# A change to a kernel

A Trainium2 kernel in raw Bass. Each change is traced through the code before it is run; then its result is given, and at the end why.

## The inputs

From the reference program:

~~~python
D_MODEL = 1024
BATCH = 1
SEQ = 256
DEPTH = 2
HEAD_DIM = 64
FOX_HEADS = 8
SB_HEADS = 8
DIFF_HEADS = 4
DIFF_VDIM = 2 * HEAD_DIM
FOX_WIDTH = FOX_HEADS * HEAD_DIM
SB_WIDTH = SB_HEADS * HEAD_DIM
DIFF_QK_WIDTH = DIFF_HEADS * 2 * HEAD_DIM
DIFF_V_WIDTH = DIFF_HEADS * DIFF_VDIM
BRANCH_WIDTH = 512
N_BRANCHES = 3
Q_BLOCK = 128
FFN_DIM = 3584
N_EXPERTS = 8
TOP_K = 2
RMS_EPS = 1e-6
ALIBI_MAX_BIAS = 8.0
N_DENSE = (DEPTH + 1) // 2
N_MOE = DEPTH // 2
SPLIT_SIZES = (FOX_WIDTH, FOX_WIDTH, FOX_WIDTH, FOX_HEADS,
               SB_WIDTH, SB_WIDTH, SB_WIDTH,
               DIFF_QK_WIDTH, DIFF_QK_WIDTH, DIFF_V_WIDTH,
               N_BRANCHES * D_MODEL)
IN_DIM = sum(SPLIT_SIZES)
kernel_name = 'hybrid_fox_stickbreak_diffattn_moe_block'
_drawn_inputs = setup_inputs
def setup_inputs(seed: int = 0) -> dict:
    key = jax.random.key(seed)
    ks = jax.random.split(key, 20)
    f32 = jnp.float32
    def nrm(k, shape, s):
        return jax.random.normal(k, shape, f32) * s
    return {
        'x': nrm(ks[0], (BATCH, SEQ, D_MODEL), 1.0),
        'c': nrm(ks[1], (BATCH, D_MODEL), 1.0),
        'w_ada': nrm(ks[2], (DEPTH, 2, D_MODEL, 3 * D_MODEL), D_MODEL ** -0.5),
        'b_ada': nrm(ks[3], (DEPTH, 2, 3 * D_MODEL), 0.01),
        'norm_g': 1.0 + nrm(ks[4], (DEPTH, 4, D_MODEL), 0.02),
        'w_in': nrm(ks[5], (DEPTH, D_MODEL, IN_DIM), D_MODEL ** -0.5),
        'fox_f_bias': 2.0 + nrm(ks[6], (DEPTH, FOX_HEADS), 0.5),
        'diff_lambda': nrm(ks[7], (DEPTH, 4, HEAD_DIM), 0.1),
        'diff_subln_g': 1.0 + nrm(ks[8], (DEPTH, DIFF_VDIM), 0.02),
        'w_branch': nrm(ks[9], (DEPTH, N_BRANCHES, BRANCH_WIDTH, D_MODEL), BRANCH_WIDTH ** -0.5),
        'w_out': nrm(ks[10], (DEPTH, D_MODEL, D_MODEL), D_MODEL ** -0.5),
        'ffn_w_gate': nrm(ks[11], (N_DENSE, D_MODEL, FFN_DIM), D_MODEL ** -0.5),
        'ffn_w_up': nrm(ks[12], (N_DENSE, D_MODEL, FFN_DIM), D_MODEL ** -0.5),
        'ffn_w_down': nrm(ks[13], (N_DENSE, FFN_DIM, D_MODEL), FFN_DIM ** -0.5),
        'moe_router': nrm(ks[14], (N_MOE, D_MODEL, N_EXPERTS), D_MODEL ** -0.5),
        'moe_w_gate': nrm(ks[15], (N_MOE, N_EXPERTS, D_MODEL, FFN_DIM), D_MODEL ** -0.5),
        'moe_w_up': nrm(ks[16], (N_MOE, N_EXPERTS, D_MODEL, FFN_DIM), D_MODEL ** -0.5),
        'moe_w_down': nrm(ks[17], (N_MOE, N_EXPERTS, FFN_DIM, D_MODEL), FFN_DIM ** -0.5),
    }
def setup_inputs(seed=0):
    import zlib
    import numpy as np
    out = dict(_drawn_inputs(seed))
    spreads = {}
    factors = {}
    for name, (base, spread) in spreads.items():
        noise = np.random.default_rng([zlib.crc32(name.encode()), seed]).standard_normal(out[name].shape)
        drawn = base * np.exp(spread * noise) if base else spread * noise
        out[name] = __import__('jax').numpy.asarray(drawn.astype(out[name].dtype))
    for name, factor in factors.items():
        out[name] = (out[name] * factor).astype(out[name].dtype)
    return out
~~~

## The kernel

This version passes the check below. Parts that the changes do not touch are left out, as marked.

~~~python
import math
from contextlib import ExitStack
import concourse.bass as bass
from concourse import mybir
F32 = mybir.dt.float32
F32R = mybir.dt.float32r
I32 = mybir.dt.int32
ACT = mybir.ActivationFunctionType
ALU = mybir.AluOpType
AX = mybir.AxisListType
P = 128
D = 1024
SEQ = 256
TILES = SEQ // P
KC = D // P
HEAD = 64
NE = 8
FFN = 3584
NB = 512
UC = 2
FB = FFN // NB
HALF = D // NB
FOX, SB, DIFF = range(3)
# ... lines 24 to 26 left out
RAW = 6
SPLIT = 4
# ... lines 29 to 39 left out
MAX_OVER = 3
WIDE = 1024
UNIT = UC * WIDE
MOE_RAW = 6
FT = 4
# ... lines 45 to 48 left out
MOE_SIZE = [UNIT // 2 if f == FT - 1 else UNIT for _, f in MOE_ORDER for _ in range(4)]
# ... lines 50 to 60 left out
UNITS = []
for _j, (_kind, _n, _c) in enumerate(JOBS[:-2]):
    _k = 4 if _kind == "br" else KC
    UNITS += [(_j, c, c == 0, c + UC == _k) for c in range(0, _k, UC)]
for _lo in (0, 4):
# ... lines 66 to 81 stand in the diff
        late = HEADS[k][0] == DIFF
        ev += [(at, "scores", k), (at + 1, "exp", k), (at + 3 + late, "probsT", k), (at + 5 + late, "values", k)]
        if late:
            ev.append((at + 2, "combine", k))
        elif HEADS[k][0] == FOX:
            ev.append((at + 2, "norm", k))
# ... lines 88 to 95 stand in the diff
    order = {"evac": 0, "gates": 0, "merge": 0, "values": 2, "probsT": 3, "oT": 4, "pair": 6, "scores": 6}
# ... lines 97 to 104 stand in the diff
ADA_MIX = {0: [(1, 1), (1, 0), (0, 2), (1, 2)], 1: [(3, 1), (3, 0), (2, 2), (3, 2)]}
MIX_PIECES = 4 * KC
# ... lines 107 to 111 left out
def build(nc, x, c, w_ada, b_ada, norm_g, w_in, fox_f_bias, diff_lambda, diff_subln_g, w_branch,
# ... lines 113 to 115 left out
    with ctx:
        def sb(name, shape, dt=F32, into=ctx):
            line = LINE if name in FED_TO_PE else ALIGN
            gap = -(-(-nc.sbuf_base // 32) * 32) % line
            if gap:
                into.enter_context(nc.sbuf_tensor(f"before_{name}", [P, gap // 4], F32))
            return into.enter_context(nc.sbuf_tensor(name, shape, dt))
        def sem(name):
            return ctx.enter_context(nc.semaphore(name))
# ... lines 125 to 127 left out
        hT_hi = sb("hT_hi", [P, KC, SEQ], F32R, into=token_stack)
        hT_lo = sb("hT_lo", [P, KC, SEQ], F32R, into=token_stack)
# ... lines 130 to 139 left out
        ada_sum = sb("ada_sum", [P, 4, D])
        ada_bias = sb("ada_bias", [P, D])
        mod_col = sb("mod_col", [P, 2, KC])
        g_col = sb("g_col", [P, KC, 4])
        diag = sb("diag", [P, TILES, P])
        full = sb("full", [P, 2, UC, SEQ])
# ... lines 146 to 148 left out
        g_post = sb("g_post", [P, D])
        c_col = sb("c_col", [P, KC])
        c_silu = sb("c_silu", [P, KC])
        ident = sb("ident", [P, P])
        ident_r = sb("ident_r", [P, P], F32R)
        ones = sb("ones", [P, P])
# ... lines 155 to 165 left out
        mix = ExitStack()
# ... lines 167 to 172 left out
        probsT = sb("probsT", [P, 2, 3 * P], into=mix)
        soft = sb("soft", [P, 2, 3 * P], into=mix)
        stay = sb("stay", [P, 3 * P], into=mix)
        tail = sb("tail", [P, 3 * P], into=mix)
# ... lines 177 to 202 stand in the diff
        start_stack.close()
        spare_stack = ExitStack()
# ... lines 205 to 233 left out
        own_sel = sb("own_sel", [P, TILES, P], F32R, into=moe_stack)
        expert_f = sb("expert_f", [P, 16], into=moe_stack)
# ... lines 236 to 241 stand in the diff
        out_rows = nc.dram_tensor("out_rows", [(NE + MAX_OVER) * P, D], F32, kind="Internal").ap()
        BLANK = ([(slot_rows, b) for b in range(NE + MAX_OVER + 1)]
                 + [(out_rows, NE - 1 + j) for j in range(MAX_OVER + 1)])
        ps = ctx.enter_context(nc.psum_tensor("ps", [P, 8, NB], F32))
        psT = ps[:, 6]
        psO = ps[:, 7]
        raw_landed = [sem(f"raw_landed{i}") for i in range(RAW)]
        moe_landed = [sem(f"moe_landed{i}") for i in range(MOE_RAW)]
# ... lines 250 to 262 stand in the diff
        hT_filled, hT_half, hT_ready = sem("hT_filled"), sem("hT_half"), sem("hT_ready")
# ... lines 264 to 292 left out
        full_by_act, full_by_dve = sem("full_by_act"), sem("full_by_dve")
# ... lines 294 to 303 left out
        MIX_AT = [0, MIX_UNITS + PASS_UNITS]
# ... lines 305 to 346 left out
        def moe_w(i):
            s = i % SPLIT
            pair = (hi_wide[:, s], lo_wide[:, s]) if s < SPLIT // 2 else (
                w_hi_more[:, s - SPLIT // 2], w_lo_more[:, s - SPLIT // 2])
            return [w[:, 0:MOE_SIZE[i]] for w in pair]
        def moe_steps(f, pas):
            return pas * FT + (FB + f)
# ... lines 354 to 360 stand in the diff
            elif kind == "out":
                w, at = w_out[layer], NB * col
            elif kind == "gl":
                w, at = w_in[layer], W_OFF["gl"] + n * D + NB * col
# ... lines 365 to 371 stand in the diff
        def y_block(s, i, t):
            c = i if s % 2 else 1 - i
# ... lines 374 to 379 stand in the diff
            bank = ([[6, 7, 0, 2], [1, 3, 6, 7]] if s == 1 else [[4, 5, 6, 7], [2, 3, 4, 5]])[t][b]
            return ps[:, bank, 0:SEQ].rearrange("p (c k) -> p c k", k=P)
# ... lines 382 to 406 left out
        def by_tile(hT, c0=0, nc_=KC):
            return hT[:, c0:c0 + nc_, :].rearrange("p c (t k) -> p t c k", t=TILES)
        def ada_rows(s):
            return w_ada[s // 2, s % 2].rearrange("(p k) n -> k p n", k=KC)
# ... lines 411 to 418 left out
        def _(sp):
            def load_unit(u, src):
# ... lines 421 to 423 left out
                sp.dma_start(slot, src).then_inc(raw_landed[s], 16)
            def load_piece(p, s, part, c0):
# ... lines 426 to 428 left out
                row = w[c0] if isinstance(c0, int) else w[bass.ds(c0, 1)].rearrange("o p n -> p (o n)")
                sp.dma_start(ada_piece[:, p[0] % ADA], row[:, part * D:(part + 1) * D]
                             ).then_inc(ada_landed[p[0] % ADA], 16)
            def load_bias(k, s, part):
                sp.wait_ge(bias_used, k)
                sp.dma_start(ada_bias[0:1, :], b_ada[s // 2, s % 2:s % 2 + 1, part * D:(part + 1) * D]
                             ).then_inc(bias_landed, 16)
            def load_g(s):
# ... lines 437 to 452 stand in the diff
                                     ).then_inc(small_landed, 16)
                        sp.dma_start(dl[:], diff_lambda[layer:layer + 1].partition_broadcast(P)
                                     ).then_inc(small_landed, 16)
                        sp.dma_start(subln[:], diff_subln_g[layer:layer + 1, :].partition_broadcast(P)
# ... lines 457 to 463 stand in the diff
                        if p % KC == 0:
                            load_bias(BIAS0[2 * layer] + p // KC, s, part)
# ... lines 466 to 473 stand in the diff
            def ffn(u0, w_gate, w_up, w_down):
                def wide(at, step, w, cols):
                    for k in range(4):
                        load_unit((u0 + at + k, step), chunks(w)[:, UC * k:UC * (k + 1), cols])
                def down(at, step, f):
                    rows = w_down.rearrange("(f r) n -> f r n", r=NB)
                    rows = rows[f] if isinstance(f, int) else rows[bass.ds(f, 1)].rearrange("o r n -> (o r) n")
# ... lines 481 to 518 left out
            def moe(pas, e, begun=0):
                first = isinstance(pas, int) and pas == 0
                for i in range(begun, MOE_UNITS):
# ... lines 522 to 525 left out
                    src = moe_source(i, e)
                    sp.dma_start(moe_raw(i).rearrange("p (c n) -> p c n", n=src.shape[2]), src
                                 ).then_inc(moe_landed[i % MOE_RAW], 16)
                    if i == 12 and not first:
                        sp.wait_ge(out_copied, pas)
                        sp.wait_ge(rows_zeroed, 16 * len(BLANK))
# ... lines 532 to 537 left out
                    if i == 20:
                        if not first:
                            sp.wait_ge(out_stored, pas * 16)
# ... lines 541 to 548 stand in the diff
                    for part, tile in enumerate((ada_bias, g_post)):
                        sp.dma_start(tile[0:1, :], b_ada[0, 0:1, part * D:(part + 1) * D]).then_inc(bias_landed, 16)
# ... lines 551 to 558 left out
            for i in range(MOE_RAW // 2):
                src = moe_source(i, 0)
# ... lines 561 to 579 left out
        def _(pool):
# ... lines 581 to 586 left out
            own(nc.gpsimd.affine_select(out=ident[:], in_=ident[:], compare_op=ALU.not_equal, fill=1.0,
                                        base=0, pattern=[[-1, P]], channel_multiplier=1))
            own(nc.gpsimd.affine_select(out=tri[:], in_=ones[:], compare_op=ALU.is_ge, fill=0.0,
                                        base=0, pattern=[[1, P]], channel_multiplier=-1))
            nc.gpsimd.affine_select(out=tri_strict[:], in_=ones[:], compare_op=ALU.is_gt, fill=0.0,
                                    base=0, pattern=[[1, P]], channel_multiplier=-1).then_inc(consts_ready, 1)
# ... lines 593 to 600 stand in the diff
                own(nc.gpsimd.memset(cum[:], 0.0))
                own(nc.gpsimd.memset(key_rows[:], 1.0))
                own(nc.gpsimd.affine_select(out=key_rows[:], in_=key_rows[:], compare_op=ALU.is_ge, fill=0.0,
                                            base=-16, pattern=[[0, 1]], channel_multiplier=1))
                own(nc.gpsimd.affine_select(out=key_rows[:], in_=key_rows[:], compare_op=ALU.is_ge, fill=0.0,
                                            base=31, pattern=[[0, 1]], channel_multiplier=-1))
# ... lines 607 to 647 left out
        def _(pe):
# ... lines 649 to 715 left out
            def of(hi, lo):
                return lambda t, c: (hi[:, c, t * P:(t + 1) * P], lo[:, c, t * P:(t + 1) * P])
# ... lines 718 to 732 left out
            ada_rows_summed = ada_sum.rearrange("p a n -> p (a n)")
            def column_sum(s, i, tile, part, blocks=range(KC)):
                for k in blocks:
# ... lines 736 to 744 stand in the diff
                    last = mm(ps[:, 0, (KC + k) * 4:(KC + k + 1) * 4], g_pre[:, k * P:(k + 1) * P], ident[:, 0:4],
                              start=True, stop=True)
                last.then_inc(g_turned, 1)
            def on_zeros(bank, n):
                for _ in range(n):
                    mm(ps[:, bank], zero_r[:, 0:P], zero_r[:], start=True, stop=True)
# ... lines 751 to 769 left out
            def mixer(layer):
# ... lines 771 to 911 left out
                def diff_values(k):
                    hd = HEADS[k][1]
                    pe.wait_ge(t_read, uses0 + T_AT[("probsT", k)] + 1)
                    pe.wait_ge(o_ready, heads0 + k)
                    if hd == 0:
                        pe.wait_ge(job_read, job_reads(layer, 3 * DIFF))
                    for b in range(TILES):
                        o = diff_out(k, b)
                        for s in range(b + 1):
# ... lines 921 to 932 stand in the diff
                            event(ev.pop(0))
                        continue
                    if i == MIX_UNITS - 4:
                        pe.wait_ge(mT_ready, 2 * layer + 2)
                        event(ev.pop(0))
# ... lines 938 to 948 stand in the diff
                                pe.wait_ge(job_read, job_reads(layer, before))
                        if j in (9, 10):
                            pe.wait_ge(scale_ready, 2 * (2 * layer + 1) + j - 8)
                        if kind == "br" and n == DIFF:
                            pe.wait_ge(t_read, uses0 + T_AT[("oT", 1)] + 1)
                        elif kind == "br":
                            pe.wait_ge(o_ready, heads0 + 8 * (n + 1))
                    if kind == "out" and opens:
                        pe.wait_ge(mT_ready, 2 * layer + 1)
# ... lines 958 to 965 stand in the diff
                            event(ev.pop(0))
                    banks = [ps[:, b0], ps[:, b0 + 1]]
                    if kind in "qk":
                        turned_unit((MIX_AT[layer] + i, 0), banks, c0, opens, closes, half_way)
# ... lines 970 to 973 left out
            def ffn(u0):
                tiles = range(TILES)
                gates = [ps[:, 4 + t] for t in tiles]
# ... lines 977 to 1097 left out
            def add_last():
                for t in range(TILES):
# ... lines 1100 to 1104 left out
                    for b in range(HALF):
                        pe.wait_ge(last_lo, b + 1)
                        cols = slice(WIDE + b * NB, WIDE + (b + 1) * NB)
# ... lines 1108 to 1118 left out
            pe.wait_ge(consts_ready, 1)
            pe.wait_ge(rows_blank, 1)
# ... lines 1121 to 1133 stand in the diff
            def turn_raw(t):
                pe.wait_ge(gate_ready, 3)
                pe.wait_ge(x_ready, 5 + t)
                for k in range(KC):
                    last = nc.tensor.transpose(raw_x(t, k // 4)[:, k % 4], xs[:, t, k * P:(k + 1) * P], ident[:])
                    if k % 4 == 3:
                        last.then_inc(hT_filled, 1)
            def logits(t, half):
                pe.wait_ge(hT_ready, raw_left(t, half) + 1)
# ... lines 1143 to 1172 left out
        def _(act):
# ... lines 1174 to 1182 left out
            def split_to(n):
                while done[0] < n:
                    split((done[0], 0))
                    done[0] += 1
# ... lines 1187 to 1205 left out
            def square_rows(s, t):
                if s:
                    act.wait_ge(x_ready, 2 * (s - 1) + t + 1)
                elif t == 0:
                    act.wait_ge(x_landed, 16)
                own(go(mod_junk[:], xs[:, t], ACT.Square, accum_out=stat[:, 10 + t:11 + t]))
                own(go(stat[:, 12 + t:13 + t], stat[:, 10 + t:11 + t], ACT.Ln, bias=eps_col[:, 0:1],
                       scale=1.0 / D))
                go(stat[:, 14 + t:15 + t], stat[:, 12 + t:13 + t], ACT.Exp, scale=-0.5).then_inc(rstd_ready, 1)
# ... lines 1215 to 1260 left out
            def last_close():
                for t in range(TILES):
                    for b in range(HALF):
# ... lines 1264 to 1266 left out
                        act.sem_inc(block_squared, 1)
                        if b == 0:
                            own(go(stat[:, 4 + t:5 + t], stat[:, 2 * t:2 * t + 1], ACT.Identity,
                                   bias=eps_col[:, 0:1], scale=1.0 / D))
                    own(go(stat[:, 6 + t:7 + t], stat[:, 2 * t + 1:2 * t + 2], ACT.Ln, bias=stat[:, 4 + t:5 + t],
                           scale=1.0 / D))
# ... lines 1273 to 1297 stand in the diff
            def mixer(layer):
# ... lines 1299 to 1305 stand in the diff
                        act.wait_ge(small_landed, 64 * (layer + 1))
                        go(wff_split[:, :, 0], wff[:], ACT.Copy).then_inc(wff_half, 1)
                    elif what == "ff":
                        act.wait_ge(t_filled, uses0 + T_AT[e[1:]] + 1)
                        act.wait_ge(gates_blank, layer + 1)
                        go(cumT[0:16, :], psT[0:16, 0:SEQ], ACT.Copy).then_inc(t_read, 1)
                    elif what == "consts":
# ... lines 1313 to 1316 left out
                        go(mask_r[:], maskf.rearrange("p (m k) -> p m k", m=2), ACT.Copy).then_inc(mask_ready, 1)
                    elif what == "logf":
# ... lines 1319 to 1321 left out
                        go(fgate[:, 2], fgate[:, 1], ACT.Ln, bias=one_col[:, 0:1]).then_inc(fsoft_ready, 1)
                    elif what == "lam":
                        act.wait_ge(lam_a, layer + 1)
                        go(lam[:, 2:4], lam[:, 0:2], ACT.Exp).then_inc(lam_b, 1)
                    elif what == "cumT":
                        act.wait_ge(t_filled, uses0 + T_AT[e[1:]] + 1)
                        go(cumT[:], psT[:, 0:SEQ], ACT.Copy).then_inc(t_read, 1)
                    elif what == "evac":
# ... lines 1330 to 1336 stand in the diff
                            go(values_in[:, n % 2], src, ACT.Copy).then_inc(job_read, 1)
                        else:
                            go(qkT[:, n % 2, "qk".index(kind)].rearrange("p (a c) k -> p a (c k)", a=2), src, ACT.Copy,
                               scale=HEAD ** -0.5 if kind == "q" else 1.0).then_inc(job_read, 1)
# ... lines 1341 to 1348 left out
                    elif what == "exp":
                        k = e[2]
                        branch = HEADS[k][0]
                        before = k - 1 if branch == DIFF else k - 2
# ... lines 1353 to 1384 left out
                    elif what == "gates":
                        _, _, n, col = e
# ... lines 1387 to 1390 left out
                        go(staged[:], ps[:, pair(j):pair(j) + 2], ACT.Sigmoid).then_inc(job_read, 1)
                    elif what == "mergedT":
                        half = e[2]
                        act.wait_ge(mT_filled, 2 * layer + half + 1)
                        dst = by_tile(hT_hi, 4 * half, 4)
                        for t in range(TILES):
# ... lines 1397 to 1403 stand in the diff
            def ffn(u0):
                gates, ups = ps[:, 4:6], ps[:, 6:8]
                def silu(f, at, step):
                    act.wait_ge(unit_used, place((u0 + at, step)))
                    if not isinstance(f, int):
                        act.wait_ge(act_done, f)
                    go(gate_s[:], gates, ACT.Silu).then_inc(silu_done, 1)
# ... lines 1411 to 1429 left out
            def moe(pas, last_one=False):
# ... lines 1431 to 1500 left out
                go(xg_hi[:], xg_full, ACT.Copy).then_inc(xg_half, 1)
                splits(46, 48)
            def result(n):
                act.wait_ge(unit_used, n * MOE_UNITS + FFN_AT[1])
                act.wait_ge(out_free, n)
                go(half_rows(e_out), ps[:, 0:2], ACT.Copy).then_inc(out_copied, 1)
            act.wait_ge(c_landed, 16)
            go(c_silu[:], c_col[:], ACT.Silu).then_inc(c_ready, 1)
# ... lines 1509 to 1515 stand in the diff
            ffn(FFN_AT[0])
# ... lines 1517 to 1523 left out
            for t in range(TILES):
                go(h[:, t], xs[:, t], ACT.Copy, scale=stat[:, 14 + t:15 + t]).then_inc(xhat_ready, 1)
# ... lines 1526 to 1550 left out
        def _(dve):
# ... lines 1552 to 1560 left out
            def split_to(n):
                while done[0] < n:
                    split((done[0], 0))
                    done[0] += 1
# ... lines 1565 to 1583 left out
            def scale(s, i):
                dve.wait_ge(mod_summed, 2 * s + i + 1)
                sums = ps[:, sums_bank(s, i), i * KC:(i + 1) * KC]
                if i == 0:
                    stt(mod_col[:, 0], sums, 1.0, g_col[:, :, s], ALU.add, ALU.mult).then_inc(scale_ready, 1)
                else:
                    copy(mod_col[:, 1], sums).then_inc(scale_ready, 1)
# ... lines 1591 to 1664 left out
            def last_close():
                dve.wait_ge(gate_ready, 4)
                def scaled(t, b):
                    cols = slice(b * NB, (b + 1) * NB)
                    own(tt(h[:, t, cols], ps[:, 4 + 2 * t + b], mod_gate[:, cols], ALU.mult))
                for t in range(TILES):
                    for b in range(HALF):
                        dve.wait_ge(block_squared, 2 * t + b + 1)
# ... lines 1673 to 1693 stand in the diff
                heads0, uses0 = NH * layer, NT * layer
                base = MIX_AT[layer]
                def event(e):
# ... lines 1697 to 1701 left out
                    elif what == "ffback":
                        dve.wait_ge(t_filled, uses0 + T_AT[e[1:]] + 1)
                        tt(fgate[:, 0], psT[:, 0:16].rearrange("p (t n) -> p t n", t=TILES),
                           f_bias[:].unsqueeze(1).to_broadcast([P, TILES, 8]), ALU.add).then_inc(fpre_ready, 1)
# ... lines 1706 to 1799 left out
                    elif what == "merge":
# ... lines 1801 to 1807 stand in the diff
                            tt(dst, br, staged[:], ALU.mult).then_inc(merged_ready, 1)
                        else:
                            own(tt(staged[:], br, staged[:], ALU.mult))
                            tt(dst, dst, staged[:], ALU.add).then_inc(merged_ready, 1)
# ... lines 1812 to 1817 left out
                    elif what == "mergedT":
                        half = e[2]
                        dve.wait_ge(mT_half, 2 * layer + half + 1)
                        for t in range(TILES):
                            last = tt(by_tile(hT_lo, 4 * half, 4)[:, t],
                                      ps[:, 4 + 2 * half + t].rearrange("p (c k) -> p c k", k=P),
                                      by_tile(hT_hi, 4 * half, 4)[:, t].bitcast(F32), ALU.subtract)
                        last.then_inc(mT_ready, 1)
                limit = base + MIX_UNITS
# ... lines 1827 to 1833 stand in the diff
                        s, part = ADA_MIX[layer][p // KC]
# ... lines 1835 to 1837 left out
            def ffn(u0):
# ... lines 1839 to 1842 left out
                def product(f, at, step):
                    dve.wait_ge(silu_done, f + 1)
                    dve.wait_ge(unit_used, place((u0 + at, step)))
# ... lines 1846 to 2019 left out
            def rows_of_slots():
# ... lines 2021 to 2032 left out
                copy(row_i[:], row_f[:]).then_inc(row_ready, 1)
            def last_result():
                for b in range(HALF):
                    cols = slice(WIDE + b * NB, WIDE + (b + 1) * NB)
# ... lines 2037 to 2042 left out
            dve.sem_inc(rows_blank, 1)
# ... lines 2044 to 2069 stand in the diff
            done[0] = FFN_AT[0] + PASS_UNITS
            seam(1, MIX_AT[1])
# ... lines 2072 to 2080 left out
            last.then_inc(full_by_dve, 1)
# ... lines 2082 to 2099 left out
def kernel(**inputs):
# ... lines 2101 to 2106 left out
    for name in _INS:
        a = _np.ascontiguousarray(inputs[name])
        arrays[f"in_{name}_dram"] = a
        args.append(nc.dram_tensor(f"in_{name}_dram", a.shape, _mybir.dt.from_np(a.dtype), kind="ExternalInput").ap())
    for i, (shape, dtype) in enumerate(_OUTS):
        dt = _mybir.dt.from_np(_np.dtype(dtype))
        args.append(nc.dram_tensor(f"out_{i}_dram", shape, dt, kind="ExternalOutput").ap())
# ... lines 2114 to 2116 left out
~~~

## The check

Each version is built for the chip and then run in the instruction-level simulator with its race detector on. The run must end, and the outputs must be finite and agree with the reference within bounds. A version can fail by a data race, a semaphore race, a deadlock, NaN or inf, wrong values, a read of memory that it has not written, or a refusal by the build. The simulator fills memory that was never written with NaN and refuses most reads of bytes that still belong to an earlier tile. The race detector takes semaphore waits and drains, with what follows from them, as order. Queue order serves between TensorE's matmuls and transposes, except in the row-tile case below; on another engine it does not order a compute instruction's write after an earlier compute instruction's read, whatever the distance. It also counts as data races, when nothing orders them, two engines on one PSUM bank and 32-partition quadrant, reads included; two matmuls from different row tiles of one tiling mode into one bank and quadrant; and two Pool instructions in which different Q7 cores both read or both write the same 16 partitions, the cores being counted from each operand's start partition. A wait on an engine's compute instruction covers its earlier compute instructions. Most reads of SBUF or PSUM bytes last written under another tensor's name are refused, padding included.

## Change 1, to the kernel above

~~~diff
--- before.py
+++ after.py
@@ -66,16 +66,23 @@
     for _c in range(HALF):
         UNITS += [(len(JOBS) - 2 + _c, c, c == 0, c + UC == KC) for c in (_lo, _lo + UC)]
 assert len(UNITS) == MIX_UNITS
-JOB_END = {u[0]: i for i, u in enumerate(UNITS)}
+FIRST_UNITS = 12
+EARLY = [u for lo in (0, KC // 2) for u in UNITS[:FIRST_UNITS] if lo <= u[1] < lo + KC // 2]
+UNITS = [EARLY + UNITS[FIRST_UNITS:], UNITS]
+JOB_END = [{u[0]: i for i, u in enumerate(units)} for units in UNITS]
 HEADS = [(FOX, h) for h in range(8)] + [(SB, h) for h in range(8)] + [(DIFF, h) for h in range(4)]
 PAIR_AT = [13, 16, 19, 22] + [26, 29, 32, 35]
 SCORE_AT = [at + half for at in PAIR_AT for half in range(2)] + [39, 42, 45, 48]
-def mixer_events():
-    ev = [(0, "wff"), (3, "ff"), (3.5, "ffback"), (4, "logf"), (4, "lam"), (5, "lam2"), (6, "consts"),
-          (7, "cum"), (10, "cumT")]
+def mixer_events(layer):
+    if layer:
+        ev = [(0, "wff"), (3, "ff"), (3.5, "ffback"), (4, "logf"), (4, "lam"), (5, "lam2"), (6, "consts"),
+              (7, "cum"), (10, "cumT")]
+    else:
+        ev = [(5, "wff"), (6.5, "ff"), (7, "ffback"), (8, "logf"), (8, "lam"), (8, "lam2"), (9, "consts"),
+              (9.5, "cum"), (10.5, "cumT")]
     for n in range(3):
-        e = 12 * n
-        ev += [(e + (4 if n == 2 else 3), "evac", 3 * n), (e + 7, "evac", 3 * n + 1), (e + 11, "evac", 3 * n + 2)]
+        for j in range(3 * n, 3 * n + 3):
+            ev.append((JOB_END[layer][j] + (j == 3 * DIFF), "evac", j))
     for pair, at in enumerate(PAIR_AT):
         ev.append((at, "pair", 2 * pair))
     for k, at in enumerate(SCORE_AT):
@@ -88,8 +95,8 @@
     ev += [(55, "diffnorm"), (56, "diffscale"), (60, "oT", 0), (62, "oT", 1)]
     for n in range(3):
         for c in range(HALF):
-            ev.append((JOB_END[9 + 4 * n + 2 * c], "gates", n, c))
-            ev.append((JOB_END[9 + 4 * n + 2 * c + 1], "merge", n, c))
+            ev.append((JOB_END[layer][9 + 4 * n + 2 * c], "gates", n, c))
+            ev.append((JOB_END[layer][9 + 4 * n + 2 * c + 1], "merge", n, c))
     ev += [(69, "mergedT", 0), (73, "mergedT", 1)]
     ev += [(at + part / 2, "mod", i, part) for i, at in enumerate(MOD_AT) for part in range(KC // UC)]
     ev.append((GATE_AT, "gate"))
@@ -97,8 +104,10 @@
     return sorted(ev, key=lambda x: (x[0], 2.5 if x[1:] == ("evac", 6) else order.get(x[1], 1)))
 GATE_AT = MIX_UNITS - 4
 MOD_AT = [32, 36.5]
-EVENTS = mixer_events()
-T_USES = [e[1:] for e in EVENTS if e[1] in ("ff", "ffback", "cum", "cumT", "probsT", "oT")]
+EVENTS = [mixer_events(layer) for layer in range(2)]
+T_USES, T_USES_LATER = [[e[1:] for e in events if e[1] in ("ff", "ffback", "cum", "cumT", "probsT", "oT")]
+                        for events in EVENTS]
+assert T_USES == T_USES_LATER
 T_AT = {key: i for i, key in enumerate(T_USES)}
 NT = len(T_USES)
 NH = len(HEADS)
@@ -177,26 +186,27 @@
         dist_r = sb("dist_r", [P, 3 * P], F32R, into=mix)
         slope_r = sb("slope_r", [P, 4, P], F32R, into=mix)
         mask_r = sb("mask_r", [P, 2, P], F32R, into=mix)
+        cum_mov = sb("cum_mov", [P, 3 * P], F32R, into=mix)
+        wff_split = sb("wff_split", [P, KC, 2, 8], F32R, into=mix)
+        fgate = sb("fgate", [P, 4, TILES, 8], into=mix)
+        cum_split = sb("cum_split", [P, TILES, 16], F32R, into=mix)
+        hstat = sb("hstat", [P, 4, 12], into=mix)
+        dstat = sb("dstat", [P, 2, 8], into=mix)
+        behind_start = sb("behind_start", [P, P, 2], into=mix)
         maskf = sb("maskf", [P, 2 * P], into=mix)
         distf = sb("distf", [P, 3 * P], into=mix)
         zeros = sb("zeros", [P, SEQ], into=mix)
         wff = sb("wff", [P, KC, 8], into=mix)
-        wff_split = sb("wff_split", [P, KC, 2, 8], F32R, into=mix)
         f_bias = sb("f_bias", [P, 8], into=mix)
-        fgate = sb("fgate", [P, 4, TILES, 8], into=mix)
         cum = sb("cum", [P, TILES, P], into=mix)
         cumT = sb("cumT", [P, SEQ], into=mix)
         gate_sum = sb("gate_sum", [P, 8], into=mix)
-        cum_mov = sb("cum_mov", [P, 3 * P], F32R, into=mix)
         cum_sel = sb("cum_sel", [P, 8, P], F32R, into=mix)
-        cum_split = sb("cum_split", [P, TILES, 16], F32R, into=mix)
         own_rows = sb("own_rows", [P, 8], into=mix)
         key_rows = sb("key_rows", [P, 1], into=mix)
         dl = sb("dl", [P, 4, HEAD], into=mix)
         lam = sb("lam", [P, 8], into=mix)
         subln = sb("subln", [P, P], into=mix)
-        hstat = sb("hstat", [P, 4, 12], into=mix)
-        dstat = sb("dstat", [P, 2, 8], into=mix)
         mix.close()
         start_stack = ExitStack()
         ada_start = sb("ada_start", [P, KC, 2, D], into=start_stack)
@@ -236,6 +246,7 @@
         expert_i = sb("expert_i", [P, 16], I32, into=moe_stack)
         moe_stack.close()
         e_out = ada_bias
+        x_kept = h[:, 0].rearrange("p (a n) -> p a n", a=HALF)
         diff_rows = full.rearrange("p t c n -> p t (c n)")
         y_rows = ada_sum.rearrange("p (q t) n -> p q t n", q=2)
         slot_rows = nc.dram_tensor("slot_rows", [(NE + MAX_OVER + 1) * P, D], F32, kind="Internal").ap()
@@ -250,13 +261,14 @@
         hi_ready, lo_ready, unit_used = sem("hi_ready"), sem("lo_ready"), sem("unit_used")
         ada_landed = [sem(f"ada_landed{i}") for i in range(ADA)]
         ada_used, bias_landed, bias_used = sem("ada_used"), sem("bias_landed"), sem("bias_used")
-        start_landed = [sem(f"start_landed{i}") for i in range(KC)]
+        start_landed = [sem(f"start_landed{i}") for i in range(2 * KC)]
         start_used, x_landed, c_landed = sem("start_used"), sem("x_landed"), sem("c_landed")
         small_landed, gpre_landed, gpost_landed = sem("small_landed"), sem("gpre_landed"), sem("gpost_landed")
         router_landed, consts_ready, mixconst_ready = sem("router_landed"), sem("consts_ready"), sem("mixconst_ready")
         mask_ready, c_ready = sem("mask_ready"), sem("c_ready")
         sums_bcast, gate_ready, scale_ready = sem("sums_bcast"), sem("gate_ready"), sem("scale_ready")
         mod_summed = sem("mod_summed")
+        first_summed, first_scaled, x_saved = sem("first_summed"), sem("first_scaled"), sem("x_saved")
         rows_blank, xhat_ready, g_turned = sem("rows_blank"), sem("xhat_ready"), sem("g_turned")
         y_squared, y_scaled, y_done = sem("y_squared"), sem("y_scaled"), sem("y_done")
         rstd_ready, x_ready, diag_ready = sem("rstd_ready"), sem("x_ready"), sem("diag_ready")
@@ -354,7 +366,7 @@
         def chunks(w):
             return w.rearrange("(c p) n -> p c n", p=P)
         def unit_source(layer, i):
-            j, c0, _, _ = UNITS[i]
+            j, c0, _, _ = UNITS[layer][i]
             kind, n, col = JOBS[j]
             if kind == "br":
                 w, at = w_branch[layer, n], NB * col
@@ -365,7 +377,9 @@
             else:
                 w, at = w_in[layer], W_OFF[f"{kind}{n}"]
             return chunks(w)[:, c0:c0 + UC, at:at + NB]
-        def pair(j):
+        def pair(j, layer=1):
+            if layer == 0 and j == 2:
+                return 4
             return (j % 2) * 2 if j < len(JOBS) - 2 else 2 * JOBS[j][2]
         def half_rows(tile, n0=0):
             return tile.rearrange("p (a n) -> p a n", a=HALF)
@@ -374,6 +388,12 @@
             return ps[:, 2 * c + t], slice(c * NB, (c + 1) * NB)
         def sums_bank(s, i):
             return [i, 2 - 2 * i, 6 + i, 2 - 2 * i][s]
+        def first_bank(half, pair_):
+            return 6 * half + pair_
+        def half_cols(half):
+            return slice(half * NB, (half + 1) * NB)
+        def kept_x(k):
+            return x_kept[:, (k - 4) // UC, (k % UC) * SEQ:(k % UC + 1) * SEQ]
         def turned_x(k):
             return ps[:, 4 + k // UC, (k % UC) * SEQ:(k % UC + 1) * SEQ]
         def turned_pair(s, t, b):
@@ -437,16 +457,18 @@
                 if s:
                     sp.wait_ge(gate_ready, s)
                 else:
-                    sp.wait_ge(start_used, 2 * KC)
+                    sp.wait_ge(start_used, 4 * KC)
                 sp.dma_start(g_post[:], rows_of_g(s // 2, 2 * (s % 2) + 1)).then_inc(gpost_landed, 16)
+            def load_start(half, k):
+                rows = ada_rows(0)[k][:, 0:2 * D].rearrange("p (a n) -> p a n", a=2)
+                sp.dma_start(ada_start[:, k, :, half_cols(half)], rows[:, :, half_cols(half)]
+                             ).then_inc(start_landed[half * KC + k], 16)
             def mixer(layer):
                 p = 0
                 for i in range(MIX_UNITS):
                     if i == RAW:
                         if layer:
                             sp.wait_ge(y_squared, 8)
-                        else:
-                            sp.wait_ge(start_used, 2 * KC)
                         sp.dma_start(wff[:], chunks(w_in[layer])[:, :, W_OFF["ff"]:W_OFF["ff"] + 8]
                                      ).then_inc(small_landed, 16)
                         sp.dma_start(f_bias[:], fox_f_bias[layer:layer + 1, :].partition_broadcast(P)
@@ -457,7 +479,7 @@
                                      ).then_inc(small_landed, 16)
                         if layer == 0:
                             sp.dma_start(wr[:], chunks(moe_router[0])).then_inc(router_landed, 16)
-                    if i == RAW + 4:
+                    if i == 2 * RAW + 4:
                         load_g(2 * layer)
                     while p < MIX_PIECES and PIECE_AT[p] + PIECE_LEAD <= i:
                         s, part = ADA_MIX[layer][p // KC]
@@ -466,8 +488,11 @@
                         load_piece((PIECE0[2 * layer] + p, 0), s, part, p % KC)
                         p += 1
                     load_unit((MIX_AT[layer] + i, 0), unit_source(layer, i))
-                    if layer == 0 and i % 5 == 4 and i // 5 < len(BLANK):
-                        rows, b = BLANK[i // 5]
+                    if layer == 0 and 1 <= i < 1 + KC // 2:
+                        for k in (2 * i - 2, 2 * i - 1):
+                            load_start(1, k)
+                    if layer == 0 and i >= 16 and i % 4 == 0:
+                        rows, b = BLANK[i // 4 - 4]
                         sp.dma_start(rows[b * P:(b + 1) * P].rearrange("p (a n) -> p a n", a=HALF),
                                      zero_r[:].bitcast(F32).unsqueeze(1).to_broadcast([P, HALF, NB])
                                      ).then_inc(rows_zeroed, 16)
@@ -541,8 +566,7 @@
                         sp.sem_inc(out_free, 1)
             sp.dma_start(c_col[:], c.rearrange("b (p k) -> p (b k)", p=P)).then_inc(c_landed, 16)
             for k in range(KC):
-                sp.dma_start(ada_start[:, k], ada_rows(0)[k][:, 0:2 * D].rearrange(
-                    "p (a n) -> p a n", a=2)).then_inc(start_landed[k], 16)
+                load_start(0, k)
                 if k == 0:
                     sp.wait_ge(consts_ready, 1)
                     sp.wait_ge(rows_blank, 1)
@@ -593,8 +617,6 @@
             for layer in range(2):
                 if layer:
                     pool.wait_ge(y_squared, 8)
-                else:
-                    pool.wait_ge(start_used, 2 * KC)
                 own(nc.gpsimd.memset(cumT[:], 0.0))
                 nc.gpsimd.tensor_tensor(gate_sum[:], ident[:, 0:8], ident[:, 8:16], ALU.add).then_inc(gates_blank, 1)
                 own(nc.gpsimd.memset(zeros[:], 0.0))
@@ -736,9 +758,15 @@
                     last = mm(ps[:, sums_bank(s, i), i * KC + k:i * KC + k + 1],
                               tile[:, part * D + k * P:part * D + (k + 1) * P], ones[:, 0:1], start=True, stop=True)
                 return last
-            def first_modulation(i):
-                pe.wait_ge(start_used, 2 * KC - 1 + i)
-                column_sum(0, i, ada_rows_summed, 1 - i).then_inc(mod_summed, 1)
+            def first_sums(half):
+                pe.wait_ge(start_used, 2 * KC * (half + 1))
+                for pair_ in range(2):
+                    for i in range(2):
+                        for k in range(4 * half + UC * pair_, 4 * half + UC * pair_ + UC):
+                            last = mm(ps[:, first_bank(half, pair_), i * KC + k:i * KC + k + 1],
+                                      ada_rows_summed[:, (1 - i) * D + k * P:(1 - i) * D + (k + 1) * P], ones[:, 0:1],
+                                      start=True, stop=True)
+                    last.then_inc(mod_summed if half else first_summed, 1)
             def turn_g():
                 pe.wait_ge(gpre_landed, 16)
                 for k in range(KC):
@@ -921,12 +949,12 @@
                             last = mm(o, probsT[:, k % 2, (b + s) * P:(b + s + 1) * P],
                                       values_in[:, DIFF % 2, s, hd * P:(hd + 1) * P], start=s == 0, stop=s == b)
                     last.then_inc(values_done, 1)
-                ev = list(EVENTS)
+                ev, units = list(EVENTS[layer]), UNITS[layer]
                 if layer:
                     banks = [ps[:, pair(0)], ps[:, pair(0) + 1]]
                     first_units(2, [((MIX_AT[1] + i, 0), banks, of(hT_hi, hT_lo), c0)
-                                    for i, (_, c0, _, _) in enumerate(UNITS[:4])])
-                for i, (j, c0, opens, closes) in enumerate(UNITS):
+                                    for i, (_, c0, _, _) in enumerate(units[:4])])
+                for i, (j, c0, opens, closes) in enumerate(units):
                     kind, n, col = JOBS[j]
                     if layer and i < 4:
                         while ev and ev[0][0] == i:
@@ -938,11 +966,11 @@
                         assert not ev
                         last_units(2 * layer, [
                             ((MIX_AT[layer] + i + m, 0), [ps[:, pair(jm) + t] for t in range(TILES)],
-                             of(hT_hi, hT_lo), cm, m % 2 == 1) for m, (jm, cm, _, _) in enumerate(UNITS[-4:])])
+                             of(hT_hi, hT_lo), cm, m % 2 == 1) for m, (jm, cm, _, _) in enumerate(units[-4:])])
                         return
                     if opens:
                         before = j - 2
-                        if before >= 0:
+                        if before >= 0 and pair(j, layer) == pair(j):
                             if JOBS[before][0] == "br":
                                 pe.wait_ge(merged_ready, merges(layer, before))
                             else:
@@ -958,8 +986,11 @@
                     if kind == "out" and c0 == 4:
                         pe.wait_ge(mT_ready, 2 * layer + 2)
                     sta = of(oT_hi[:, n % 2], oT_lo[:, n % 2]) if kind == "br" else of(hT_hi, hT_lo)
-                    b0 = pair(j)
-                    if j == 0:
+                    b0 = pair(j, layer)
+                    if layer == 0 and i == FIRST_UNITS // 2:
+                        pe.wait_ge(x_saved, 1)
+                        first_sums(1)
+                    if layer == 0 and i < FIRST_UNITS:
                         before_first(c0)
                     def half_way():
                         while ev and ev[0][0] < i:
@@ -1121,13 +1152,12 @@
             on_zeros(1, 14)
             for k in range(KC):
                 pe.wait_ge(start_landed[k], 16)
-                on_zeros(1, 4)
+                on_zeros(1, 2)
                 if k == 2:
                     turn_g()
                 if k == 5:
                     turn_rows()
-            for i in range(2):
-                first_modulation(i)
+            first_sums(0)
             mixer(0)
             ffn(FFN_AT[0])
             mixer(1)
@@ -1273,25 +1303,25 @@
                     go(stat[:, 8 + t:9 + t], stat[:, 6 + t:7 + t], ACT.Exp, scale=-0.5).then_inc(rstd_ready, 1)
             def modulated(out, rows, k):
                 return go(out, rows, ACT.Identity, bias=mod_col[:, 1, k:k + 1], scale=mod_col[:, 0, k:k + 1])
-            def first_norm():
-                for t in range(TILES):
-                    square_rows(0, t)
-                split_to(1)
-                act.wait_ge(scale_ready, 2)
-                for b in range(KC // UC):
+            def first_norm(half):
+                x_of = kept_x if half else turned_x
+                for b in (2 * half, 2 * half + 1):
                     if b % 2 == 0:
-                        act.wait_ge(hT_filled, b + 1)
-                        if b:
-                            act.wait_ge(hT_ready, b - 1)
+                        act.wait_ge(scale_ready if half else first_scaled, 1)
+                        if half:
+                            act.wait_ge(hT_ready, 1)
+                        else:
+                            act.wait_ge(hT_filled, 1)
                         for k in range(UC):
-                            last = modulated(full[:, b % 2, k], turned_x(UC * b + k), UC * b + k)
+                            last = modulated(full[:, 0, k], x_of(UC * b + k), UC * b + k)
                         last.then_inc(full_by_act, 1)
-                        act.wait_ge(full_by_act, b // 2 + 1)
+                        act.wait_ge(full_by_act, half + 1)
                     else:
-                        act.wait_ge(full_by_dve, b // 2 + 1)
+                        act.wait_ge(full_by_dve, half + 1)
                     go(hT_hi[:, UC * b:UC * b + UC], full[:, b % 2], ACT.Copy).then_inc(hT_half, 1)
-                    if b < 2:
-                        split_to(2 + b)
+            def keep_x():
+                act.wait_ge(hT_filled, KC // UC)
+                go(x_kept, ps[:, 6:8], ACT.Copy).then_inc(x_saved, 1)
             def first_block(i):
                 act.wait_ge(moe_landed[i], moe_landings(i, 0))
                 go(moe_w(i)[0], moe_raw(i), ACT.Copy).then_inc(hi_ready, 1)
@@ -1299,7 +1329,7 @@
                 heads0, uses0 = NH * layer, NT * layer
                 base = MIX_AT[layer]
                 def job_wait(j):
-                    act.wait_ge(unit_used, base + JOB_END[j] + 1)
+                    act.wait_ge(unit_used, base + JOB_END[layer][j] + 1)
                 def event(e):
                     what = e[1]
                     if what == "wff":
@@ -1330,7 +1360,7 @@
                         j = e[2]
                         kind, n, _ = JOBS[j]
                         job_wait(j)
-                        src = ps[:, pair(j):pair(j) + 2]
+                        src = ps[:, pair(j, layer):pair(j, layer) + 2]
                         if kind == "v":
                             if n == DIFF:
                                 act.wait_ge(values_done, heads0 + 8)
@@ -1397,7 +1427,7 @@
                             last = go(dst[:, t], ps[:, 4 + 2 * half + t].rearrange("p (c k) -> p c k", k=P), ACT.Copy)
                         last.then_inc(mT_half, 1)
                 limit = base + MIX_UNITS
-                for e in EVENTS:
+                for e in EVENTS[layer]:
                     split_to(min(base + int(e[0]) + 1 + AHEAD, limit))
                     event(e)
                 split_to(limit)
@@ -1509,7 +1539,14 @@
             act.wait_ge(consts_ready, 1)
             go(ident_r[:], ident[:], ACT.Copy)
             use_exp_ln()
-            first_norm()
+            for t in range(TILES):
+                square_rows(0, t)
+            split_to(1)
+            first_norm(0)
+            split_to(2)
+            keep_x()
+            split_to(FIRST_UNITS // 2 + 1)
+            first_norm(1)
             mixer(0)
             use_exp_ln()
             seam(0, FFN_AT[0])
@@ -1673,21 +1710,41 @@
                         scaled(t, b)
                     dve.wait_ge(rstd_ready, 15 + t)
                     stt(xs[:, t], h[:, t], stat[:, 8 + t:9 + t], xs[:, t], ALU.mult, ALU.add).then_inc(x_ready, 1)
-            def first_norm():
-                dve.wait_ge(scale_ready, 2)
-                for b in range(KC // UC):
-                    if b % 2 == 0:
-                        dve.wait_ge(hT_filled, b + 2)
-                        if b:
-                            dve.wait_ge(hT_ready, b)
-                        for k in range(UC):
-                            own(modulated(full[:, 1, k], turned_x(UC * b + UC + k), UC * b + UC + k))
-                        dve.sem_inc(full_by_dve, 1)
+            def start_sums(half, k):
+                cols = half_cols(half)
+                dve.wait_ge(start_landed[half * KC + k], 16)
+                if k == 0:
+                    dve.wait_ge(bias_landed, 32)
+                for i, (part, row) in enumerate(((1, g_post), (0, ada_bias))):
+                    if k:
+                        dve.wait_ge(start_used, 2 * (half * KC + k - 1) + i + 1)
+                    stt(ada_sum[:, part, cols], ada_start[:, k, part, cols], c_silu[:, k:k + 1],
+                        ada_sum[:, part, cols] if k else row[:, cols], ALU.mult, ALU.add).then_inc(start_used, 1)
+            def first_scale(half):
+                for pair_ in range(2):
+                    b = 2 * half + pair_
+                    blocks = slice(UC * b, UC * b + UC)
+                    bank = ps[:, first_bank(half, pair_)]
+                    dve.wait_ge(mod_summed if half else first_summed, pair_ + 1)
+                    own(stt(mod_col[:, 0, blocks], bank[:, blocks], 1.0, g_col[:, blocks, 0], ALU.add, ALU.mult))
+                    copy(mod_col[:, 1, blocks], bank[:, KC + UC * b:KC + UC * b + UC]
+                         ).then_inc(scale_ready if half else first_scaled, 1)
+            def first_norm(half):
+                b = 2 * half + 1
+                if half:
+                    dve.wait_ge(scale_ready, 2)
+                    dve.wait_ge(hT_ready, 2)
+                    dve.wait_ge(x_saved, 1)
+                else:
+                    dve.wait_ge(first_scaled, 2)
+                    dve.wait_ge(hT_filled, 2)
+                for k in range(UC):
+                    own(modulated(full[:, 1, k], (kept_x if half else turned_x)(UC * b + k), UC * b + k))
+                dve.sem_inc(full_by_dve, 1)
+                for b in (2 * half, 2 * half + 1):
                     dve.wait_ge(hT_half, b + 1)
                     tt(hT_lo[:, UC * b:UC * b + UC], full[:, b % 2], hT_hi[:, UC * b:UC * b + UC].bitcast(F32),
                        ALU.subtract).then_inc(hT_ready, 1)
-                    if b < 2:
-                        split_to(2 + b)
             def modulated(out, rows, k):
                 return ts(out, rows, mod_col[:, 0, k:k + 1], mod_col[:, 1, k:k + 1], ALU.mult, ALU.add)
             def mixer(layer):
@@ -1801,7 +1858,7 @@
                         _, _, n, col = e
                         j = 9 + 4 * n + 2 * col + 1
                         dve.wait_ge(job_read, job_reads(layer, j - 1))
-                        dve.wait_ge(unit_used, base + JOB_END[j] + 1)
+                        dve.wait_ge(unit_used, base + JOB_END[layer][j] + 1)
                         br = ps[:, pair(j):pair(j) + 2]
                         dst = h[:, :, col * NB:(col + 1) * NB]
                         if n == 0:
@@ -1827,7 +1884,7 @@
                 p = 0
                 for i in range(MIX_UNITS):
                     split_to(min(base + i + 1 + AHEAD, limit))
-                    for e in EVENTS:
+                    for e in EVENTS[layer]:
                         if int(e[0]) == i:
                             event(e)
                     while p < MIX_PIECES and PIECE_AT[p] <= i:
@@ -2044,26 +2101,26 @@
             dve.wait_ge(c_ready, 1)
             dve.wait_ge(consts_ready, 1)
             for k in range(KC):
-                dve.wait_ge(start_landed[k], 16)
-                if k == 0:
-                    dve.wait_ge(bias_landed, 32)
-                for i, (part, row) in enumerate(((1, g_post), (0, ada_bias))):
-                    if k:
-                        dve.wait_ge(start_used, 2 * (k - 1) + i + 1)
-                    stt(ada_sum[:, part], ada_start[:, k, part], c_silu[:, k:k + 1],
-                        ada_sum[:, part] if k else row[:], ALU.mult, ALU.add).then_inc(start_used, 1)
-                if k == 0:
-                    dve.wait_ge(start_used, 2)
-                    dve.sem_inc(bias_used, 2)
-                if k == 3:
+                start_sums(0, k)
+                if k == 4:
                     for t in range(TILES):
                         diagonal(0, t)
                     dve.wait_ge(g_turned, 1)
                     own(copy(g_col[:], ps[:, 0, 4 * KC:8 * KC].rearrange("p (k a) -> p k a", a=4)))
             split_to(1)
-            for i in range(2):
-                scale(0, i)
-            first_norm()
+            first_scale(0)
+            first_norm(0)
+            split_to(2)
+            for k in range(KC):
+                start_sums(1, k)
+                if k == 0:
+                    dve.wait_ge(start_used, 2 * KC + 2)
+                    dve.sem_inc(bias_used, 2)
+                if k % 2 == 1:
+                    split_to(3 + k // 2)
+            split_to(FIRST_UNITS // 2 + 1)
+            first_scale(1)
+            first_norm(1)
             mixer(0)
             seam(0, FFN_AT[0])
             ffn(FFN_AT[0])
~~~

### Trace

1. Hunks in order.
- `UNITS` and `JOB_END` become per-layer lists. Layer 0 runs its first 12 units as `EARLY`, and `mixer_events(layer)` shifts the early events.
- `EVENTS` becomes per layer, with an assert on `T_USES`.
- The mix tensors are reordered and `behind_start` (1024 bytes per partition) is added.
- `x_kept` names `h[:, 0]`. Eight more `start_landed` semaphores appear, plus `first_summed`, `first_scaled` and `x_saved`.
- `pair(j, layer)` puts job 2 of layer 0 in banks 4 and 5. `first_bank`, `half_cols` and `kept_x` are new.
- SP splits the start loads into halves, drops a `start_used` wait, and moves `load_g` and the BLANK stores.
- Pool drops its `start_used` wait.
- PE gets `first_sums(half)`. ACT and DVE get halved norms.

2. Unit order. For lo=0 the filter keeps j=0 c0/c2, j=1 c0/c2 and j=2 c0/c2 as units 0..5. For lo=4 it keeps the c4/c6 units as 6..11. The ends are `JOB_END[0]` = 7, 9, 11 for jobs 0..2. Jobs 3, 4 and 5 keep 15, 19 and 23. Job 6 ends at 27, and +1 gives 28, the old `e + 4`. Layer 1 gives 3, 7, 11, as before. Start and close flags travel with each unit, and the three open groups sit in banks 0-1, 2-3 and 4-5, so no `first_mm` clears another group's bits.

3. BLANK. It has 12 + 4 = 16 entries. There are 36+36+8 = 80 units. i = 16, 20, ..., 76 gives indices 0..15, exactly 16 stores, so `16 * len(BLANK)` is still reached.

4. Start sums. Half 0 raises `start_used` to 16 and half 1 to 32. At half=1, k=1 the wait is 2*8+i+1 = 17+i; at k=7 it is 29+i. The k=0 trip reads the bias row and writes `ada_sum` columns 512..1023, while PE reads columns 0..511 for k 0..3. Could SP overwrite `g_post` or `ada_bias` too early? `load_g` waits 4*KC = 32, and `bias_used` rises only after `start_used` 18.

5. Start loads and SP. Units 0..4 are loaded without a start wait, and `load_start(1, k)` goes out at i=1..4 for k pairs 0-1 to 6-7. SP first meets `start_used >= 32` at i=16. DVE gets there with nothing from SP that stands behind those loads, so no cycle forms.

6. Splits with four slots. DVE goes to 3, 4, 5 and 6 inside the half 1 sums, then 7. The split of unit 6 reuses unit 2's slot. Units 0..5 need only `hT_ready` 2, available after `first_norm(0)`. ACT takes `split_to(2)`, `keep_x`, `split_to(7)`, so the hi parts also advance. PE stops at i=6 for `x_saved` and `start_used` 32, neither of which needs unit 6. No deadlock here.

7. PSUM at the start. Half 0 sums use banks 0 and 1. The `g_col` copy out of bank 0 is at k == 4, inside `own`, and `first_sums(0)` waits for 16. The pair increments separate the two banks, so DVE reads bank 0 while PE writes bank 1. Unit 0 overwrites these banks; `before_first(c0)` has its body left out, but by its use it waits for `hT_ready`, which DVE raises after `first_scale(0)`.

Turned x fills banks 4..7. ACT reads bank 4, DVE bank 5, and unit 4 writes banks 4-5 after unit 1's wait for chunk pair 1, so both reads are over. `keep_x` reads 6 and 7 after `hT_filled` 4, and `first_sums(1)` writes them after `pe.wait_ge(x_saved, 1)`.

8. Does "ff" on psT, bank 6, meet DVE's read of the half 1 sums? Event 6.5 runs in unit 7's `half_way`. Unit 7 has c0=6 and follows `hT_ready` of the last chunks, later than `first_scale(1)`. The same wait gives ff its whole `hT`.

9. Norm buffers. For half 1, ACT rewrites `full[:, 0]` after `hT_ready` 1, which follows both DVE's subtract and `hT_half` 1, so ACT's own read is covered. DVE rewrites `full[:, 1]` after `hT_ready` 2, which follows ACT's copy of b=1. ACT reads `x_kept` after `scale_ready` 1, which passes through PE's `x_saved` wait. `kept_x(4..7)` maps to the halves and offsets of `turned_x`. Final counts are `hT_ready` 4, `hT_half` 4, `full_by_*` 2, `scale_ready` 2 and `mod_summed` 2, all as before.

10. `ada_sum` is rewritten by later pieces. DVE has by then waited for `mod_summed` 2, which follows the PE reads. The first merge writes `h` long after the kept copy is read.

11. Events in layer 0. ff 6.5, ffback 7, logf/lam/lam2 8, consts 9, cum 9.5, cumT 10.5 keep the T order, so the assert holds. ACT at 6.5 splits through unit 6+AHEAD while PE runs ff in unit 7, so AHEAD of at least 1 serves. Layer 1's old "ff" at 3 has the same need.

12. Memory. `ada_start` takes 65536 bytes from the mix base. Pool's cumT, zeros, gate_sum, key_rows and cum, and SP's wff, f_bias, dl and subln now stand behind `behind_start`. Do these clear 65536 bytes? The tensors from probsT to `behind_start` sum to 17536. The rest is left out (qkT, values_in, oT and others), so the total cannot be formed. ACT's write of `wff_split`, which stands in front, comes after `first_norm(1)`, hence after all start reads. Whether pool's unseen lines write `slope_r` or `dist_r` is not shown.

13. Bank 4 again: pair 0 of scores is at 13, and job 2's evacuation at 11 reads banks 4-5. PE runs event 13 right after unit 13. ACT splits unit 13 before evac 2 only if AHEAD is 2 or more; with 1 or less the unit's own wait for its split orders the read. The scores' waits and banks and AHEAD are left out, so this stays open. Job 4 at i=16 waits for job 2's read; job 2 skips the wait on job 0 because it no longer shares its bank.

14. Weighing: every printed count and wait closes. The riskiest access is the PE write of the first scores where job 2 was just held, next the unseen end of `ada_start`. The line that closes most of the new start is `pe.wait_ge(x_saved, 1)` with the `hT_ready` chain. The forecast is a pass, with a data race as the alternative.

Verdict before the run: it passes the check (chance of passing: 71 in 100).

### Result

The version passed the check.

## Why change 1 passed

A near version deadlocked:

~~~text
DeadlockException: Deadlock detected!
simulate(): machine quiescent with 21 timeline(s) still parked — deadlock:
  core 0 I-101: parked on SemWait { wait: SyncWait { sync_type: semaphore, id: 117, ant_name: Some("ada_used"), wait_mode: sem_ge_imm, wait_value: Some(1), wait_reg: None }, receive_overhead_ns: 0 }
  core 0 I-10561: parked on SemWait { wait: SyncWait { sync_type: semaphore, id: 150, ant_name: Some("mod_summed"), wait_mode: sem_ge_imm, wait_value: Some(1), wait_reg: None }, receive_overhead_ns: 7 }
[cut]
~~~

From that version to this one:

~~~diff
--- before.py
+++ after.py
@@ -971,5 +971,5 @@
                     if opens:
                         before = j - 2
-                        if before >= 0:
+                        if before >= 0 and pair(j, layer) == pair(j):
                             if JOBS[before][0] == "br":
                                 pe.wait_ge(merged_ready, merges(layer, before))
~~~

The easiest place to break is unit 4 of layer 0. `EARLY` opens job 2 there, while job 0 closes only at unit 7. Job 0's `evac` waits for `JOB_END[layer][j] + 1` = 8 units, so PE must not wait for that read before unit 4. With `pair(j, layer) == pair(j)`, the test compares 4 with 0 and skips the wait. Skipping is safe for banks: job 2 accumulates in banks 4 and 5, job 0 in 0 and 1. Job 4 returns to bank 0 and still waits for job 2's read, the later of the two evacuations.

The near version had only `if before >= 0:`. PE then waits at unit 4 for job 0's `job_read`, ACT needs units PE has not issued, and PE never reaches `first_sums(1)` at unit 6. Only that call raises `mod_summed` for half 1. The message shows I-10561 parked on `mod_summed` at 1, which matches `first_scale(1)` on DVE. I-101 on `ada_used` is likely SP waiting further downstream. The PE wait itself is cut from the message, so its part is read from the code. The rule is in the code: a wait may not precede, in its own queue, the work its increment depends on.

On a chip. No chip run of this version is shown, and a pass in the simulator leaves that open.

The trace in hindsight. The forecast was right, but the deciding reason was only half given. Step 6 ends "No deadlock here" after testing the stop at i=6; it never tests job 2's opening at unit 4, where the guard matters. Step 13 notes that "job 2 skips the wait on job 0", for the bank reason only, without the cycle.

Step 11 is false in "Layer 1's old "ff" at 3 has the same need". Layer 1 issues units 0 to 3 in `first_units` and runs that event in the `i < 4` branch, before unit 4; ACT's `split_to` of 4 + AHEAD suffices even at AHEAD 0.

The counts 16 stores, 80 units and 17536 bytes recompute correctly. Steps 7, 12 and 13 lean on left-out lines. The pass settles their doubts for the simulator: `before_first`, the end of `ada_start`, and the scores after job 2.

To carry over. When units are reordered so that a job opens before an earlier one closes, check each bank-reuse wait at the opening: its increment must not depend on units that stand later in the same PE queue, and a skipped wait must go with a separate bank or quadrant, or with other waits or drains that already order the accesses.
